# Moving the level exponents of mixer heads 1 to 3 from the vector engine to the GPSIMD queue

A Trainium2 kernel in raw Bass, reviewed for correctness before it was run.

## The reference

~~~python
import jax, jax.numpy as jnp
from jax import lax
import numpy as np
D_MODEL = 1024
BATCH = 1
SEQ = 512
DEPTH = 2
PLE_DIM = 256
FOX_HEADS = 8
FOX_HEAD_DIM = 64
FOX_WIDTH = FOX_HEADS * FOX_HEAD_DIM
HG_HEADS = 4
HG_KEY_DIM = 128
HG_VAL_DIM = 128
HG_WIDTH = HG_HEADS * HG_VAL_DIM
MIX_WIDTH = FOX_WIDTH + HG_WIDTH
IN_COLS = 3 * FOX_WIDTH + FOX_HEADS + 4 * HG_WIDTH
QUERY_BLOCK = 128
HG_CHUNK = 32
PEER_HEADS = 8
PEER_N_KEYS = 128
PEER_N_EXPERTS = PEER_N_KEYS * PEER_N_KEYS
PEER_QUERY_DIM = 256
PEER_HALF_DIM = PEER_QUERY_DIM // 2
PEER_TOPK = 16
PEER_TOKEN_BLOCK = 128
DEEPNORM_ALPHA = (2 * DEPTH) ** 0.25
DEEPNORM_BETA = (8 * DEPTH) ** -0.25
LN_EPS = 1e-5
RMS_EPS = 1e-6
MASK_VALUE = -1e30
LB_FLOOR = 1e-30
kernel_name = 'hybrid_fox_hgrn2_peer_deepnorm'
def layer_norm(x, g, b):
    xf = x.astype(jnp.float32)
    mu = xf.mean(-1, keepdims=True)
    var = jnp.square(xf - mu).mean(-1, keepdims=True)
    return ((xf - mu) * lax.rsqrt(var + LN_EPS) * g + b).astype(x.dtype)
def rms_norm(x, g):
    xf = x.astype(jnp.float32)
    return (xf * lax.rsqrt(jnp.square(xf).mean(-1, keepdims=True) + RMS_EPS) * g).astype(x.dtype)
def fox_attention(q, k, v, log_f):
    T = q.shape[1]
    c = jnp.cumsum(log_f, axis=1).transpose(0, 2, 1)
    scale = FOX_HEAD_DIM ** -0.5
    outs = []
    for blk in range(T // QUERY_BLOCK):
        q0 = blk * QUERY_BLOCK
        q1 = q0 + QUERY_BLOCK
        s = jnp.einsum('bqhd,bkhd->bhqk', q[:, q0:q1], k[:, :q1]).astype(jnp.float32) * scale
        s = s + c[:, :, q0:q1, None] - c[:, :, None, :q1]
        mask = jnp.arange(q1)[None, :] <= jnp.arange(q0, q1)[:, None]
        pr = jax.nn.softmax(jnp.where(mask, s, MASK_VALUE), axis=-1)
        outs.append(jnp.einsum('bhqk,bkhd->bqhd', pr.astype(v.dtype), v[:, :q1]))
    return jnp.concatenate(outs, axis=1)
def hgrn2_chunkwise(q, k, log_f, v):
    B, T, H, dk = q.shape
    dv = v.shape[-1]
    n_chunks = T // HG_CHUNK
    def to_chunks(a):
        return a.reshape(B, n_chunks, HG_CHUNK, H, a.shape[-1]).transpose(1, 0, 3, 2, 4)
    causal = jnp.tril(jnp.ones((HG_CHUNK, HG_CHUNK), dtype=bool))
    def step(S, inp):
        qc, kc, lfc, vc = inp
        b = jnp.cumsum(lfc, axis=2)
        o_inter = jnp.einsum('bhtk,bhkv->bhtv', qc * jnp.exp(b), S)
        diff = b[:, :, :, None, :] - b[:, :, None, :, :]
        decay = jnp.exp(jnp.where(causal[:, :, None], diff, MASK_VALUE))
        A = jnp.einsum('bhtk,bhsk,bhtsk->bhts', qc, kc, decay)
        o_intra = jnp.einsum('bhts,bhsv->bhtv', A, vc)
        b_last = b[:, :, -1:, :]
        S_new = jnp.exp(b_last[:, :, 0, :, None]) * S + jnp.einsum('bhsk,bhsv->bhkv', kc * jnp.exp(b_last - b), vc)
        return S_new, o_inter + o_intra
    S0 = jnp.zeros((B, H, dk, dv), jnp.float32)
    _, o = lax.scan(step, S0, (to_chunks(q), to_chunks(k), to_chunks(log_f), to_chunks(v)))
    return o.transpose(1, 0, 3, 2, 4).reshape(B, T, H, dv)
def hybrid_mixer(h, w_in, fox_fb, fox_norm_g, lower_bound, hg_norm_g, w_out):
    B, T, _ = h.shape
    proj = h @ w_in
    split_at = [int(s) for s in np.cumsum([FOX_WIDTH, FOX_WIDTH, FOX_WIDTH, FOX_HEADS, HG_WIDTH, HG_WIDTH, HG_WIDTH])]
    fq, fk, fv, ff, hq, hf, hi, hg = jnp.split(proj, split_at, axis=-1)
    fq = fq.reshape(B, T, FOX_HEADS, FOX_HEAD_DIM)
    fk = fk.reshape(B, T, FOX_HEADS, FOX_HEAD_DIM)
    fv = fv.reshape(B, T, FOX_HEADS, FOX_HEAD_DIM)
    log_f_fox = jax.nn.log_sigmoid((ff + fox_fb).astype(jnp.float32))
    fox_o = fox_attention(fq, fk, fv, log_f_fox).reshape(B, T, FOX_WIDTH)
    fox_o = rms_norm(fox_o, fox_norm_g)
    z = hf.astype(jnp.float32).reshape(B, T, HG_HEADS, HG_KEY_DIM)
    lb = lower_bound.reshape(HG_HEADS, HG_KEY_DIM)
    log_f_hg = jnp.logaddexp(jnp.log(jnp.maximum(lb, LB_FLOOR)), jnp.log1p(-lb) + jax.nn.log_sigmoid(z))
    k_hg = (1.0 - lb) * jax.nn.sigmoid(-z)
    o_hg = hgrn2_chunkwise(hq.astype(jnp.float32).reshape(B, T, HG_HEADS, HG_KEY_DIM), k_hg, log_f_hg,
                           hi.astype(jnp.float32).reshape(B, T, HG_HEADS, HG_VAL_DIM))
    o_hg = rms_norm(o_hg, hg_norm_g.reshape(HG_HEADS, HG_VAL_DIM)).reshape(B, T, HG_WIDTH)
    o_hg = (o_hg * jax.nn.silu(hg.astype(jnp.float32))).astype(h.dtype)
    return jnp.concatenate([fox_o, o_hg], axis=-1) @ w_out
def peer_ffn(h, wq, keys, u, v):
    B, T, D = h.shape
    xt = h.reshape(-1, PEER_TOKEN_BLOCK, D)
    def block(xb):
        q = (xb @ wq).reshape(PEER_TOKEN_BLOCK, PEER_HEADS, 2, PEER_HALF_DIM)
        s = jnp.einsum('thpd,hpnd->thpn', q, keys).astype(jnp.float32)
        s1, i1 = lax.top_k(s[:, :, 0], PEER_TOPK)
        s2, i2 = lax.top_k(s[:, :, 1], PEER_TOPK)
        cand_s = (s1[..., :, None] + s2[..., None, :]).reshape(PEER_TOKEN_BLOCK, PEER_HEADS, PEER_TOPK * PEER_TOPK)
        cand_i = (i1[..., :, None] * PEER_N_KEYS + i2[..., None, :]).reshape(PEER_TOKEN_BLOCK, PEER_HEADS, PEER_TOPK * PEER_TOPK)
        top_s, pos = lax.top_k(cand_s, PEER_TOPK)
        idx = jnp.take_along_axis(cand_i, pos, axis=-1)
        gate = jax.nn.softmax(top_s, axis=-1)
        act = jax.nn.gelu(jnp.einsum('thkd,td->thk', u[idx], xb).astype(jnp.float32), approximate=False)
        return jnp.einsum('thk,thkd->td', (gate * act).astype(xb.dtype), v[idx])
    return lax.map(block, xt).reshape(B, T, D)
def setup_inputs(seed: int = 0) -> dict:
    key = jax.random.key(seed)
    ks = jax.random.split(key, 24)
    def nrm(k, shape, std):
        return std * jax.random.normal(k, shape, jnp.float32)
    beta = DEEPNORM_BETA
    col_scale = jnp.concatenate([
        jnp.ones((2 * FOX_WIDTH,), jnp.float32),
        jnp.full((FOX_WIDTH,), beta, jnp.float32),
        jnp.ones((FOX_HEADS + 2 * HG_WIDTH,), jnp.float32),
        jnp.full((HG_WIDTH,), beta, jnp.float32),
        jnp.ones((HG_WIDTH,), jnp.float32)])
    return {
        'x': nrm(ks[0], (BATCH, SEQ, D_MODEL), 1.0),
        'p': nrm(ks[1], (DEPTH, BATCH, SEQ, PLE_DIM), 1.0),
        'emb_ln_g': 1.0 + nrm(ks[2], (D_MODEL,), 0.02),
        'emb_ln_b': nrm(ks[3], (D_MODEL,), 0.02),
        'w_in': nrm(ks[4], (DEPTH, D_MODEL, IN_COLS), D_MODEL ** -0.5) * col_scale,
        'fox_fb': 1.0 + nrm(ks[5], (DEPTH, FOX_HEADS), 0.5),
        'fox_norm_g': 1.0 + nrm(ks[6], (DEPTH, FOX_WIDTH), 0.02),
        'hg_lb_logits': nrm(ks[7], (DEPTH, HG_HEADS * HG_KEY_DIM), 0.5),
        'hg_norm_g': 1.0 + nrm(ks[8], (DEPTH, HG_WIDTH), 0.02),
        'w_out': nrm(ks[9], (DEPTH, MIX_WIDTH, D_MODEL), beta * MIX_WIDTH ** -0.5),
        'ln1_g': 1.0 + nrm(ks[10], (DEPTH, D_MODEL), 0.02),
        'ln1_b': nrm(ks[11], (DEPTH, D_MODEL), 0.02),
        'peer_wq': nrm(ks[12], (DEPTH, D_MODEL, PEER_HEADS * PEER_QUERY_DIM), D_MODEL ** -0.5),
        'peer_keys': nrm(ks[13], (DEPTH, PEER_HEADS, 2, PEER_N_KEYS, PEER_HALF_DIM), PEER_HALF_DIM ** -0.5),
        'peer_u': nrm(ks[14], (DEPTH, PEER_N_EXPERTS, D_MODEL), D_MODEL ** -0.5),
        'peer_v': nrm(ks[15], (DEPTH, PEER_N_EXPERTS, D_MODEL), beta * PEER_HEADS ** -0.5),
        'ple_gate_w': nrm(ks[16], (DEPTH, D_MODEL, D_MODEL), D_MODEL ** -0.5),
        'ple_w': nrm(ks[17], (DEPTH, PLE_DIM, D_MODEL), beta * PLE_DIM ** -0.5),
        'ln2_g': 1.0 + nrm(ks[18], (DEPTH, D_MODEL), 0.02),
        'ln2_b': nrm(ks[19], (DEPTH, D_MODEL), 0.02),
    }
def reference(x, p, emb_ln_g, emb_ln_b, w_in, fox_fb, fox_norm_g, hg_lb_logits, hg_norm_g, w_out,
              ln1_g, ln1_b, peer_wq, peer_keys, peer_u, peer_v, ple_gate_w, ple_w, ln2_g, ln2_b):
    lb_probs = jax.nn.softmax(hg_lb_logits.astype(jnp.float32), axis=0)
    lower_bounds = jnp.cumsum(lb_probs, axis=0) - lb_probs[:1]
    h = layer_norm(x, emb_ln_g, emb_ln_b)
    for i in range(DEPTH):
        mix = hybrid_mixer(h, w_in[i], fox_fb[i], fox_norm_g[i], lower_bounds[i], hg_norm_g[i], w_out[i])
        h = layer_norm(DEEPNORM_ALPHA * h + mix, ln1_g[i], ln1_b[i])
        ffn = peer_ffn(h, peer_wq[i], peer_keys[i], peer_u[i], peer_v[i])
        ple = jax.nn.sigmoid(h @ ple_gate_w[i]) * (p[i] @ ple_w[i])
        h = layer_norm(DEEPNORM_ALPHA * h + ffn + ple, ln2_g[i], ln2_b[i])
    return h
_drawn_inputs = setup_inputs
def setup_inputs(seed=0):
    import zlib
    import numpy as np
    out = dict(_drawn_inputs(seed))
    spreads = {}
    factors = {'fox_norm_g': 5.213, 'hg_norm_g': 7.826}
    for name, (base, spread) in spreads.items():
        noise = np.random.default_rng([zlib.crc32(name.encode()), seed]).standard_normal(out[name].shape)
        drawn = base * np.exp(spread * noise) if base else spread * noise
        out[name] = __import__('jax').numpy.asarray(drawn.astype(out[name].dtype))
    for name, factor in factors.items():
        out[name] = (out[name] * factor).astype(out[name].dtype)
    return out
~~~

## The kernel before

This version passed the check below.

Parts that the change does not touch are left out, as marked.

~~~python
from contextlib import ExitStack
import concourse.bass as bass
from concourse import mybir
P = 128
T = 512
D = 1024
NT = T // P
NC = D // P
FH, FD = 8, 64
FW = FH * FD
HH, HD = 4, 128
HW = HH * HD
IN_COLS = 3 * FW + FH + 4 * HW
PH, NK, TOPK = 8, 128, 16
NE = NK * NK
SLOTS = PH * TOPK
PLE = 256
BANKS = 8
PANEL = 512
KC = NC // 2
RING = 4
GROUP = 4
UPANELS = NK // GROUP
CHUNK = 4
TB = P // 4
DT = T - P
BLOCKS = DT // TB
PAIR = 2
NG = DT // CHUNK
FIRST_CHUNK = 26
TURNS = {FIRST_CHUNK - 4: 1, FIRST_CHUNK + 28: 2, FIRST_CHUNK + 60: 3}
EARLY_DOTS = 2
LATE_DOTS = 6
DOTS = [EARLY_DOTS]
for chunk_ in range(NK - FIRST_CHUNK):
    DOTS.append(min(DOTS[-1] + 1 + (chunk_ >= 58 and chunk_ % 2 == 0), SLOTS - LATE_DOTS))
FIRST_GATHER = 11
ADDED = [max(0, (tile_ - LATE_DOTS) * SLOTS // (NK - 1 - LATE_DOTS)) for tile_ in range(NK)]
UBUF, VBUF = 5, 8
URING, VRING = 3, 4
ABANKS, GBANKS, IOTA_BANK = (4, 5, 0), (1, 2), 3
PLE_BANKS = (1, 2, 0, 5, 3, 6, 4, 7)
WSLOTS = 4
TILE_SLOTS = 4
LEVELS = 8
MASKED = 6
LOW_ROW = 32
STAIR = [TOPK // (a + 1) for a in range(TOPK)]
CAND = sum(STAIR)
LN_EPS, RMS_EPS, LB_FLOOR, MASK = 1e-5, 1e-6, 1e-30, -1e30
LN_SPLIT = 2.0 ** 60
ALU = mybir.AluOpType
ACT = mybir.ActivationFunctionType
# ... lines 54 to 57 left out
AX_X = mybir.AxisListType.X
# ... lines 59 to 61 left out
def build(nc, x, pT, emb_g, emb_b, w_in, fox_fb, fox_g, lbl, hg_g, w_out, ln1_g, ln1_b,
          wq, keysT, u, v, u_rows, v_rows, gate_w, ple_w, ln2_g, ln2_b, consts, out):
    DEPTH = w_in.shape[0]
    ALPHA = (2 * DEPTH) ** 0.25
    SCALE = FD ** -0.5
    act_dram = nc.dram_tensor("act_scratch", (DEPTH, UPANELS, P, GROUP * DT), F32).ap()
    gate_dram = nc.dram_tensor("gate_scratch", (DEPTH, BLOCKS, P, NK, TB), F32).ap()
    c0 = 3 * FW + FH
    MIXER_PANELS = [(w_in, c0 + HW), (w_in, c0), (w_in, c0 + 3 * HW), (w_in, c0 + 2 * HW),
                    (w_in, 0), (w_in, FW), (w_in, 2 * FW), (w_out, 0), (w_out, PANEL)] + \
                   [(wq, PANEL * j) for j in range(4)]
    GATE_PANELS = [(gate_w, 0), (gate_w, PANEL)]
    K_U = 1 + 2 * len(MIXER_PANELS)
    K_GATE = K_U
    LOADS = K_GATE + 2 * len(GATE_PANELS)
    S_GATE = 2 + KC * (K_U - 1)
    SPLITS = S_GATE + KC * 2 * len(GATE_PANELS)
    S_WQ = 2 + 2 * KC * (len(MIXER_PANELS) - 4)
    with ExitStack() as ctx:
        def sb(name, shape, dt=F32):
            return ctx.enter_context(nc.sbuf_tensor(name, shape, dt))
        names = []
        def sig(name, per_layer, before=0):
            s = Signal(ctx.enter_context(nc.semaphore(name)), per_layer, before)
            names.append((name, s))
            return s
        ps = ctx.enter_context(nc.psum_tensor("ps", [P, BANKS, 512], F32))
        h = sb("h", [P, NT, D])
        with ExitStack() as shared:
            hT_hi, hT_lo = (shared.enter_context(nc.sbuf_tensor(n, [P, NC, T], F32R)) for n in ("hT_hi", "hT_lo"))
# ... lines 92 to 98 left out
        def half(name, n):
            return shared.enter_context(nc.sbuf_tensor(name, [P, n], F32R))
# ... lines 101 to 116 left out
        negc_parts = sb("negc_parts", [FD + LOW_ROW + FH, T], F32R)
        negc_hi, negc_lo = ([negc_parts[r:r + FH, :] for r in (at, FD + at)] for at in (0, LOW_ROW))
        head_row = sb("head_row", [FD + LOW_ROW + FH, FH], F32R)
        ff_bias = sb("ff_bias", [FH, 1])
# ... lines 121 to 127 left out
        reset = cst[:, 384 + MASKED * P:384 + MASKED * P + T]
        zeros = reset[:, 0:1].to_broadcast([P, PANEL])
        ident_b, cmask_b = cb[:, 0:128], cb[:, 128:256]
        def part(at, *shape):
            n = 1
            for s in shape:
                n *= s
            ap = arena[:, at:at + n]
            if len(shape) == 2:
                return ap.rearrange("p (a b) -> p a b", b=shape[1])
# ... lines 138 to 166 left out
        wgt0 = part(12160, SLOTS)
        gmat = arena[:, 12288:20480].rearrange("p (b i t) -> p b i t", b=2, i=NK)
        def wact(q):
            return part((23552, 0, 3072, 20480)[q % WSLOTS] if q else 6144, GROUP, DT)
        def gin(q):
            return part((6144, 1536, 4608, 22016)[q % WSLOTS] if q else 20480, BLOCKS, GROUP, TB)
        def group(q):
            return (q + UPANELS - 1) % UPANELS
        def landed(q):
            return (q - 1) % WSLOTS, 16 * ((q - 1) // WSLOTS + 1)
        u_rows_in = [part(24576, D), lng[:, 0, :], lng[:, 1, :], ng[:].rearrange("p a d -> p (a d)"),
                     pTs[:].rearrange("p a t -> p (a t)")]
        v_rows_in = [rows_mem[:, k, :] for k in range(VBUF)]
        def zed_pieces(hd):
            if hd % 2:
                return [rows_mem[:, 0:2, :].rearrange("p a (l t) -> p (a l) t", t=T),
                        rows_mem[:, 2:4, :].rearrange("p a (l t) -> p (a l) t", t=T)[:, 0:3]]
            return [lng[:].rearrange("p a (l t) -> p (a l) t", t=T),
                    pTs[:], part(6144, 1, T)]
        def zed(hd, lev):
            return [piece[:, k, :] for piece in zed_pieces(hd) for k in range(piece.shape[1])][lev - 1]
        LOW, HIGH = range(1, 5), range(5, LEVELS)
        EXP_LEVELS = {1: (1, 2), 2: (3, 4, 5), 3: (6, 7)}
        ple_rows = rows_mem[:, 5:7, :]
        pT_rows = rows_mem[:, 7, :].rearrange("p (c t) -> p c t", t=T)
        ple_gate = lng[:].rearrange("p a (b n) -> p (a b) n", n=512)
        cand_s = work[:, 0:PH * CAND].rearrange("p (h c) -> p h c", c=CAND)
        cand_i = work[:, 400:400 + PH * CAND].rearrange("p (h c) -> p h c", c=CAND)
        pick = work[:, 800:800 + TOPK * CAND].rearrange("p (k c) -> p k c", c=CAND)
        exp_u = work[:, 1600:1856].bitcast(U32).rearrange("p (a s) -> p a s", a=2)
        top_u = work[:, 1856:1920].bitcast(U32).rearrange("p (a k) -> p a k", k=TOPK)
        probs = work[:, 0:1024].rearrange("p (a n) -> p a n", a=2)
        probsT = work[:, 1024:2048].rearrange("p (a n) -> p a n", a=2)
        AT = rows_mem[:, 4, 0:4 * P].rearrange("p (a g n) -> p a g n", a=2, n=P)
        ffw = work[0:FH, 0:3 * T].rearrange("p (a t) -> p a t", a=3)
        negc = ffw[:, 1, :]
        nmax = sb("nmax", [P, 2])
        psum_p = sb("psum_p", [P, 4])
        rinv = sb("rinv", [P, 2])
        smax = sb("smax", [P, 2])
        state = sb("state", [P, HH, HD])
        spare = state[:].rearrange("p h d -> p (h d)").bitcast(BF16)
        ple_part = [work[:, 1088:1600], state[:].rearrange("p h d -> p (h d)"), part(8192, 512), pTs[:, 0, :],
# ... lines 210 to 267 left out
        d_exp = sig("d_exp", 1)
        hdec_ready = sig("hdec_ready", 1)
        qk_ready = sig("qk_ready", 12)
        v_ready = sig("v_ready", 8)
        hg_sig = sig("hg_sig", NT)
        silu_ready = sig("silu_ready", NT)
        NS = FH * NT
# ... lines 275 to 281 left out
        NH = HH * NT
        lev_ready = sig("lev_ready", 2 * HH)
        lev_exp = sig("lev_exp", 2 * HH)
        z_ready = sig("z_ready", HH)
        rinv_ready = sig("rinv_ready", NS)
        gains_read = sig("gains_read", 1)
        squares = sig("squares", 1 + NH)
        a_done = sig("a_done", NH)
        at_ready = sig("at_ready", MASKED * NH)
        o_done = sig("o_done", HH * NT)
# ... lines 292 to 373 left out
        G_PROJ = G_T1 + NC
        G_T2 = 0
        G_OUT = G_T2 + NC
        G_T3 = G_OUT + 8
        G_Q = G_T3 + NC
        Q_AT, S_AT = (0, 4, 12, 20), (8, 16, 24, 28)
# ... lines 380 to 390 left out
        def _(sp):
# ... lines 392 to 396 left out
            for layer in range(0, DEPTH):
# ... lines 398 to 421 left out
                for k in range(2, LOADS):
                    if k == 17:
                        sp.wait_ge(scored.sem, layer * scored.per_layer + 1)
                        pr.mark(sp.dma_start(ple_rows, ple_w[at].rearrange("l (c p) n -> p (l c) n", p=P)), ple_in, 16)
                        pr.mark(sp.dma_start(pT_rows, pT[at].rearrange("l (c p) t -> p (l c) t", p=P)), ple_in, 16)
                        sp.wait_ge(a_done.sem, layer * a_done.per_layer + NH)
                        for n, a in enumerate((ln1_g, ln1_b)):
                            pr.mark(sp.dma_start(lng[:, n, :], row(a)), ln1_in, 16)
# ... lines 430 to 452 left out
        def _(pe):
            pe.wait_ge(const_in.sem, 16)
            pe.wait_ge(casts.sem, casts.before)
            for layer in range(0, DEPTH):
# ... lines 457 to 554 left out
                def level_products(j):
# ... lines 556 to 558 left out
                    if j >= 1:
                        pe.wait_ge(at_ready.sem, layer * at_ready.per_layer + MASKED * j)
                    def level(lev):
                        return zed(hd, lev)[:, toks]
                    for lev in range(MASKED):
# ... lines 564 to 572 left out
                def decay_turn(j):
                    hd, i = j // NT, j % NT
                    up = hd * (NT - 1) + i
                    if up >= 1:
                        pe.wait_ge(state_ready.sem, layer * state_ready.per_layer + up)
                    pr.mark(nc.tensor.transpose(decay_bank[:, 0:P], kd[:, hd, i * P:(i + 1) * P], ident), kd_turned)
                def hg_outputs(j):
# ... lines 580 to 584 left out
                    if i > 0:
                        pe.wait_ge(state_ready.sem, layer * state_ready.per_layer + up)
                        nc.tensor.matmul(hg_o_bank[:, 0:HD], qe[:, hd, i * P:(i + 1) * P], state[:, hd, :],
                                         start=True, stop=False)
# ... lines 589 to 593 left out
                def state_update(j):
                    hd, i = j // NT, j % NT
                    up = hd * (NT - 1) + i
                    pe.wait_ge(kdT_ready.sem, layer * kdT_ready.per_layer + up + 1)
                    pr.mark(nc.tensor.matmul(decay_bank[:, 0:HD], kdT[:, up % 2, :], hi[:, i, hd * HD:(hd + 1) * HD],
                                             start=True, stop=True), u_done)
# ... lines 600 to 622 left out
                PLE_FREED = [at_ready, at_ready, probs_ready, probs_ready, state_ready, probsT_ready, o_out, fox_out]
# ... lines 624 to 671 left out
                for j in range(NK):
# ... lines 673 to 691 left out
                    if 0 <= j - FIRST_CHUNK < NG:
# ... lines 693 to 696 left out
                        if j - 1 in TURNS or j - 5 in TURNS:
                            pe.wait_ge(tab_ready.sem, layer * tab_ready.per_layer + sum(turn_ < j for turn_ in TURNS))
                        for c in range(CHUNK):
                            mm = nc.tensor.matmul(g_bank(k)[:, c * NK:(c + 1) * NK],
# ... lines 701 to 716 left out
        def _(act):
# ... lines 718 to 721 left out
            for layer in range(0, DEPTH):
# ... lines 723 to 752 left out
                pr.mark(last, d_exp)
                def level_exps(hd, levels):
                    act.wait_ge(lev_ready.sem, layer * lev_ready.per_layer + 2 * hd + (1 if levels[-1] in LOW else 2))
                    for lev in levels:
                        last = nc.scalar.activation(zed(hd, lev), zed(hd, lev), ACT.Exp)
                        if lev in (LOW[-1], HIGH[-1]):
                            pr.mark(last, lev_exp)
                act.wait_ge(lev_ready.sem, layer * lev_ready.per_layer + 2)
                for piece in zed_pieces(0):
                    last = nc.scalar.activation(piece, piece, ACT.Exp)
                pr.mark(last, lev_exp, 2)
                act.wait_ge(hdec_ready.sem, layer * hdec_ready.per_layer + 1)
                for k, dst in enumerate((fqT, fkT)):
                    for m in range(4):
# ... lines 767 to 789 left out
                def decay_copy(j):
                    hd, i = j // NT, j % NT
                    up = hd * (NT - 1) + i
                    act.wait_ge(kd_turned.sem, layer * kd_turned.per_layer + up + 1)
                    if up >= 2:
                        act.wait_ge(u_done.sem, layer * u_done.per_layer + up - 1)
                    pr.mark(nc.scalar.copy(kdT[:, up % 2, :], decay_bank[:, 0:P]), kdT_ready)
                def hg_copy(j):
# ... lines 798 to 875 left out
                def activations(j):
                    n, g = j // GROUP, j % GROUP
                    if g % PAIR == 0 and n > 0:
                        act.wait_ge(act_out[g // PAIR].sem, layer * act_out[g // PAIR].per_layer + 16 * n)
                    pr.mark(nc.scalar.activation(gact[:, g, :], a_bank(j)[:, 0:DT], ACT.Gelu), gelu_done)
                    if g % PAIR == PAIR - 1 and n < UPANELS - 1:
                        act.wait_ge(gelu_done.sem, layer * gelu_done.per_layer + j + 1)
                        g0 = g - PAIR + 1
# ... lines 884 to 886 left out
                def keep_gates(k):
                    b_, at_ = k // 8, k % 8 * CHUNK
                    if k % 8 == 0 and b_ >= 2:
                        act.wait_ge(g_out[b_ % 2].sem, layer * g_out[b_ % 2].per_layer + 16 * (b_ // 2))
                        act.wait_ge(last_gates.sem, layer * last_gates.per_layer + b_ - 1)
# ... lines 892 to 932 left out
                EXPONENTIALS = {14: 1, FIRST_CHUNK + 11: 2, FIRST_CHUNK + 51: 3}
# ... lines 934 to 964 left out
                for j in range(NK):
# ... lines 966 to 973 left out
                    if j == LATE_DOTS:
                        act.wait_ge(dotted.sem, layer * dotted.per_layer + SLOTS)
                        pr.mark(nc.scalar.activation(wgt0, act0, ACT.Gelu), gelu0_done)
                    if j % GROUP == 2 and j > 2 and j // GROUP + WSLOTS - 1 < UPANELS:
                        act.wait_ge(w_lo_ready.sem, layer * w_lo_ready.per_layer + j // GROUP * GROUP)
                        fetch(j // GROUP + WSLOTS - 1)
                root(4, rstd[:])
        @block.gpsimd
        def _(pool):
            pool.wait_ge(const_in.sem, 16)
            pool.sem_inc(ring_used.sem, ring_used.before)
            for layer in range(0, DEPTH):
                pr = Program(pool, layer)
                def split(src, n, e):
                    at = slice(e % RING * PANEL, e % RING * PANEL + PANEL)
                    pool.wait_ge(ring_used.sem, layer * SPLITS + n)
                    r_hi, r_lo = (ring_hi, ring_lo) if e < S_WQ else (ring2_hi, ring2_lo)
                    nc.gpsimd.tensor_tensor(r_hi[:, at], src, zeros, ALU.subtract).then_inc(ring_hi_ready.sem, 1)
                    pool.wait_ge(ring_hi_ready.sem, layer * SPLITS + n)
                    nc.gpsimd.tensor_tensor(r_lo[:, at], src, r_hi[:, at].bitcast(F32),
                                            ALU.subtract).then_inc(ring_lo_ready.sem, 1)
                def split_panels(first, end, k0, n0):
                    for j in range(first, end):
                        for r in range(2):
                            slot = panel_in[(k0 + r) % 2]
                            pool.wait_ge(slot.sem, layer * slot.per_layer + j * 16 + 16 * ((k0 + r) // 2 + 1))
                            for c in range(KC):
                                split(panel[:, (k0 + r) % 2, c * PANEL:(c + 1) * PANEL],
                                      j * (2 * KC) + (n0 + r * KC + c + 1), j * (2 * KC) + n0 + r * KC + c)
                pool.wait_ge(h_ready.sem, layer * h_ready.per_layer + h_ready.before)
                pool.wait_ge(panel_in[0].sem, layer * panel_in[0].per_layer + 16)
                for e in range(2):
                    split(panel[:, 0, e * PANEL:(e + 1) * PANEL], e + 1, e)
                split_panels(0, 7, 1, 2)
                pool.wait_ge(turned.sem, layer * turned.per_layer + 2 * NC)
                split_panels(7, len(MIXER_PANELS), 1, 2)
                split_panels(0, len(GATE_PANELS), K_GATE, S_GATE)
                def gather(rows, dst, s, landed):
                    pr.mark(nc.gpsimd.indirect_dma_start(
                        out=dst, out_offset=None, in_=rows,
                        in_offset=bass.IndirectOffsetOnAxis(ap=idx0[:, s:s + 1], axis=0)), landed, 16)
                def gather_u(s):
                    if s >= UBUF:
                        pool.wait_ge(dotted.sem, layer * dotted.per_layer + s - UBUF + 1)
                    gather(u_rows, u_rows_in[s % UBUF], s, u_row_in[s % UBUF])
                def gather_v(s):
                    if s >= VBUF:
                        pool.wait_ge(rows_added.sem, layer * rows_added.per_layer + s - VBUF + 1)
                    gather(v_rows, v_rows_in[s % VBUF], s, v_row_in[s % VBUF])
                sent = 0
                for j in range(NK):
                    pool.wait_ge(u_hi_ready.sem, layer * u_hi_ready.per_layer + j + 1)
                    pr.mark(nc.gpsimd.tensor_tensor(u_lo[:, j % URING].rearrange("p c n -> p (c n)"), u_tile(j),
                                                    u_hi[:, j % URING].rearrange("p c n -> p (c n)").bitcast(F32),
                                                    ALU.subtract), u_lo_ready)
                    if j == FIRST_GATHER:
                        pool.wait_ge(acc_init.sem, layer * acc_init.per_layer + 8)
                        pool.wait_ge(idx_ready.sem, layer * idx_ready.per_layer + 1)
                    while sent < min(j + 1 - FIRST_GATHER if sent < UBUF else SLOTS, UBUF + (DOTS[j - 1 - FIRST_CHUNK] if j > FIRST_CHUNK else 0),
                                     SLOTS - 1):
# ... lines 1034 to 1037 left out
                def v_lo_part(j):
                    if j % 2:
                        pool.wait_ge(v_hi_ready.sem, layer * v_hi_ready.per_layer + j + 1)
                        pr.mark(nc.gpsimd.tensor_tensor(v_lo[:, j % VRING], v_tile(j), v_hi[:, j % VRING].bitcast(F32),
                                                        ALU.subtract), v_lo_odd)
                v_lo_part(1)
                gather_u(SLOTS - 1)
                v_lo_part(3)
                pool.wait_ge(a_full.sem, layer * a_full.per_layer + NK)
                sent = 0
                for j in range(1, NK):
# ... lines 1049 to 1056 left out
        def _(dve):
# ... lines 1058 to 1062 left out
            def norm(src, step, root, signal):
# ... lines 1064 to 1072 left out
                for i in range(NT):
                    last = nc.vector.tensor_scalar(h[:, i, :], src[:, i, :], mv[:, i, 0:1], rstd[:, i:i + 1],
                                                   ALU.subtract, ALU.mult)
                step(last)
                for pair in range(0, NT, 2):
# ... lines 1078 to 1086 left out
            for k in range(DEPTH):
                last = nc.vector.tensor_tensor(lb_in[:, k, :], lb_in[:, k, :], lb_t[:, 0, :], ALU.subtract)
            last.then_inc(lb_shift.sem, 1)
            dve.wait_ge(lb_exp.sem, 1)
# ... lines 1091 to 1101 left out
            for k in range(DEPTH):
                last = nc.vector.tensor_tensor(lb_all[:, k, :], lb_all[:, k, :], lb_t[:, 0, :], ALU.subtract)
            first(last)
            first(nc.vector.memset(negc_parts[:].bitcast(F32), 0.0))
# ... lines 1106 to 1119 left out
            for layer in range(0, DEPTH):
# ... lines 1121 to 1126 left out
                def turn(g0, n):
                    for c in range(NC):
                        dve.wait_ge(hT_hi_ready.sem, layer * hT_hi_ready.per_layer + n * NC + c + 1)
                        pr.mark(nc.vector.tensor_tensor(hT_lo[:, c, :], bank(g0 + c), hT_hi[:, c, :].bitcast(F32),
                                                        ALU.subtract), hT_lo_ready)
                lb_now = lb_all[:, bass.ds(layer, 1), :].rearrange("p a h -> p (a h)")
                nc.vector.tensor_scalar(lb[:, 0, :], lb_now, LB_FLOOR, None, ALU.max)
# ... lines 1134 to 1145 left out
                step(nc.vector.scalar_tensor_tensor(out=ffw[:, 2, :], in0=ffw[:, 0, :], scalar=0.0, in1=ffw[:, 1, :],
                                                    op0=ALU.min, op1=ALU.subtract))
                step(nc.vector.memset(ffw[:, 1, :], 1.0))
                step(nc.vector.tensor_tensor_scan(out=ffw[:, 0, :], data0=ffw[:, 1, :], data1=ffw[:, 2, :],
# ... lines 1150 to 1152 left out
                step(nc.vector.tensor_copy(negc_hi[0], negc))
                for low in negc_lo:
                    last = nc.vector.tensor_tensor(low, negc, negc_hi[0].bitcast(F32), ALU.subtract)
                pr.mark(last, negc_ready)
                dve.wait_ge(hf_exp.sem, layer * hf_exp.per_layer + HH)
# ... lines 1158 to 1164 left out
                    last = nc.vector.tensor_scalar(gt[0][:, m, :], gt[0][:, m, :], lb[:, 0, m:m + 1], None, ALU.add)
                step(last)
                nc.vector.tensor_scalar(gt[1], gt[0], 1.0 / LN_SPLIT, None, ALU.max)
                pr.mark(nc.vector.tensor_scalar(gt[2], gt[0], LN_SPLIT, 1.0, ALU.mult, ALU.min), f_ready)
                dve.wait_ge(f_log.sem, layer * f_log.per_layer + 1)
                step(nc.vector.tensor_tensor(gt[1], gt[1], gt[2], ALU.add))
                for m in range(HH):
                    last = nc.vector.tensor_tensor_scan(out=b[:, m, :], data0=reset, data1=gt[1][:, m, :],
                                                        initial=0.0, op0=ALU.mult, op1=ALU.add)
                pr.mark(last, b_ready)
                for i in range(NT):
                    dve.wait_ge(hg_sig.sem, layer * hg_sig.per_layer + i + 1)
                    pr.mark(nc.vector.tensor_tensor(silu[:, i, :], silu[:, i, :], bank(G_PROJ + 9 + i), ALU.mult),
                            silu_ready)
                dve.wait_ge(b_exp.sem, layer * b_exp.per_layer + 1)
                step(nc.vector.tensor_copy(eblast[:].rearrange("p (h i) -> p h i", h=HH),
                                           qe.rearrange("p h (i t) -> p h i t", t=P)[:, :, :, P - 1]))
                dve.wait_ge(qk_ready.sem, layer * qk_ready.per_layer + 4)
                nc.vector.tensor_tensor(qe, qe, hqT, ALU.mult)
                dve.wait_ge(d_exp.sem, layer * d_exp.per_layer + 1)
                pr.mark(nc.vector.tensor_tensor(kd, kd, kT, ALU.mult), hdec_ready)
                def exponents(hd, levels):
                    if hd >= 2:
                        dve.wait_ge(a_done.sem, layer * a_done.per_layer + NT * (hd - 1))
                    for lev in levels:
                        m = 2 ** (lev - 1)
                        bb = b[:, hd, :].rearrange("p (g a m) -> p g a m", a=2, m=m)
                        dd = zed(hd, lev).rearrange("p (g a m) -> p g a m", a=2, m=m)
                        mid = bb[:, :, 0, m - 1:m].to_broadcast([P, T // (2 * m), m])
                        nc.vector.tensor_tensor(dd[:, :, 0, :], mid, bb[:, :, 0, :], ALU.subtract)
                        last = nc.vector.tensor_tensor(dd[:, :, 1, :], bb[:, :, 1, :], mid, ALU.subtract)
                    pr.mark(last, lev_ready)
                def times_keys_queries(hd, levels):
                    dve.wait_ge(lev_exp.sem, layer * lev_exp.per_layer + 2 * hd + (1 if levels[-1] in LOW else 2))
                    for lev in levels:
                        m = 2 ** (lev - 1)
                        zz, kk, qq = (x_.rearrange("p (g a m) -> p g a m", a=2, m=m)
                                      for x_ in (zed(hd, lev), kT[:, hd, :], hqT[:, hd, :]))
                        nc.vector.tensor_tensor(zz[:, :, 0, :], zz[:, :, 0, :], kk[:, :, 0, :], ALU.mult)
                        last = nc.vector.tensor_tensor(zz[:, :, 1, :], zz[:, :, 1, :], qq[:, :, 1, :], ALU.mult)
                    if levels[-1] == LEVELS - 1:
                        pr.mark(last, z_ready)
                dve.wait_ge(hdec_ready.sem, layer * hdec_ready.per_layer + 1)
                def values(dst, n):
                    for i in range(NT):
                        product(pr, n + i)
                        pr.mark(nc.vector.tensor_copy(dst[:, i, :], bank(G_PROJ + 1 + n + i)), v_ready)
                exponents(0, LOW)
                values(hi, 12)
                exponents(0, HIGH)
                times_keys_queries(0, range(1, LEVELS))
                values(fv, 24)
                def fox_max(s):
                    n = (head_tile(s)[1] + 1) * P
                    dve.wait_ge(scored.sem, layer * scored.per_layer + s + 1)
                    if s >= 2:
                        dve.wait_ge(probs_ready.sem, layer * probs_ready.per_layer + s - 1)
                        dve.wait_ge(nmax_ready.sem, layer * nmax_ready.per_layer + s - 1)
                    step(nc.vector.tensor_reduce(smax[:, s % 2:s % 2 + 1], fox_s_bank(s)[:, 0:n], AX_X, ALU.max))
                    pr.mark(nc.vector.tensor_scalar(nmax[:, s % 2:s % 2 + 1], smax[:, s % 2:s % 2 + 1], -SCALE, None,
                                                    ALU.mult), nmax_ready)
                def fox_sum(s):
                    dve.wait_ge(probs_ready.sem, layer * probs_ready.per_layer + s + 1)
                    if s >= 2:
                        dve.wait_ge(fox_out.sem, layer * fox_out.per_layer + s - 1)
                    pr.mark(nc.vector.reciprocal(rinv[:, s % 2:s % 2 + 1], psum_p[:, s % 2:s % 2 + 1]), rinv_ready)
                def fox_norm():
                    dve.wait_ge(squares.sem, layer * squares.per_layer + 1 + NH)
                    root(nc.vector.tensor_scalar(fox_ssq[:], fox_ssq[:], 1.0 / FW, RMS_EPS, ALU.mult, ALU.add))
                    step(nc.vector.reciprocal(fox_ssq[:], fox_ssq[:]))
                    dve.wait_ge(gains_in.sem, layer * gains_in.per_layer + 32)
# ... lines 1236 to 1240 left out
                def masked(j):
                    if j >= 2:
                        dve.wait_ge(o_done.sem, layer * o_done.per_layer + j - 1)
                    dve.wait_ge(a_done.sem, layer * a_done.per_layer + j + 1)
                    for k in range(3):
                        for g in range(2):
                            at, got, where = AT[:, j % 2, g, :], level_bank(g)[:, k * P:(k + 1) * P], level_mask[:, 3 * g + k, :]
                            if k == 0:
                                pr.mark(nc.vector.tensor_tensor(at, got, where, ALU.mult), at_ready)
                            else:
                                dve.wait_ge(at_ready.sem, layer * at_ready.per_layer + MASKED * j + 2 * k + g - 1)
                                pr.mark(nc.vector.copy_predicated(at, where.bitcast(U32), got), at_ready)
                def carry(j):
                    hd, i = j // NT, j % NT
                    up = hd * (NT - 1) + i
                    dve.wait_ge(u_done.sem, layer * u_done.per_layer + up + 1)
                    if i == 0:
                        ins = nc.vector.tensor_copy(state[:, hd, :], decay_bank[:, 0:HD])
                    else:
                        dve.wait_ge(state_ready.sem, layer * state_ready.per_layer + up)
                        ins = nc.vector.scalar_tensor_tensor(out=state[:, hd, :], in0=state[:, hd, :],
                                                             scalar=eblast[:, j:j + 1], in1=decay_bank[:, 0:HD],
                                                             op0=ALU.mult, op1=ALU.add)
                    pr.mark(ins, state_ready)
                for j in range(NH + 1):
                    if j < NH:
                        fox_max(2 * j)
                    if j >= 1:
                        fox_sum(2 * j - 1)
                    if j < NH:
                        fox_max(2 * j + 1)
                        masked(j)
                        ahead, turn_ = j // NT + 1, j % NT
                        if ahead < HH and turn_ < 2:
                            exponents(ahead, (LOW, HIGH)[turn_])
                        fox_sum(2 * j)
                        if ahead < HH and turn_ >= 2:
                            times_keys_queries(ahead, (LOW, HIGH)[turn_ - 2])
                    if j >= 1 and (j - 1) % NT < NT - 1:
                        carry(j - 1)
                fox_norm()
                dve.wait_ge(o_out.sem, layer * o_out.per_layer + HH * NT)
                dve.wait_ge(mix_ready.sem, layer * mix_ready.per_layer + 1)
                dve.wait_ge(squares.sem, layer * squares.per_layer + 1 + NH)
                o_hg = mix[:, :, FW:2 * FW]
                root(nc.vector.tensor_scalar(ssq[:], ssq[:], 1.0 / HD, RMS_EPS, ALU.mult, ALU.add))
                step(nc.vector.reciprocal(ssq[:], ssq[:]))
                for i in range(NT):
                    for hd in range(HH):
                        cols = slice(FW + hd * HD, FW + (hd + 1) * HD)
                        last = nc.vector.scalar_tensor_tensor(
                            out=mix[:, i, cols], in0=mix[:, i, cols], scalar=ssq[:, i * HH + hd:i * HH + hd + 1],
                            in1=ng[:, 1, hd * HD:(hd + 1) * HD], op0=ALU.mult, op1=ALU.mult)
                pr.mark(last, gains_read)
                dve.wait_ge(gains_read.sem, layer * gains_read.per_layer + 1)
                pr.mark(nc.vector.tensor_tensor(o_hg, o_hg, silu, ALU.mult), mix_ready)
# ... lines 1297 to 1329 left out
                def routing(i, k):
                    ti = top_i[i % 2].rearrange("p (h a) k -> p h a k", a=2)
                    ts = top[:, i % 2].rearrange("p (h a) k -> p h a k", a=2)
                    if k == 5:
                        step(nc.vector.tensor_scalar(ti[:, :, 0, :], ti[:, :, 0, :], float(NK), None, ALU.mult))
                        off = 0
                        for a in range(8):
                            nb = STAIR[a]
                            for src, dst in ((ts, cand_s), (ti, cand_i)):
                                nc.vector.tensor_tensor(dst[:, :, off:off + nb], src[:, :, 1, 0:nb],
                                                        src[:, :, 0, a:a + 1].to_broadcast([P, PH, nb]), ALU.add)
                            off += nb
                        for src, dst in ((ts, cand_s), (ti, cand_i)):
                            last = nc.vector.tensor_tensor(dst[:, :, off:CAND], src[:, :, 0, 8:TOPK],
                                                           src[:, :, 1, 0:1].to_broadcast([P, PH, 8]), ALU.add)
                        step(last)
                    if k in (6, 7):
# ... lines 1347 to 1357 left out
                    if k == 8:
                        pr.need(routed, pr.mark(nc.vector.tensor_copy(sel_p[:], sel_u[:]), routed))
                        pr.mark(nc.vector.tensor_tensor(gate_e[:], sel_s[:], sel_s[:, :, 0:1]
                                                        .to_broadcast([P, PH, TOPK]), ALU.subtract), sel_shift)
                    if 9 <= k < 17:
                        a = k - 9
                        places = iota_ps if i > 1 else iota
                        step(nc.vector.tensor_tensor(
                            pick, places[:, 0:CAND].rearrange("p (o c) -> p o c", o=1).to_broadcast([P, TOPK, CAND]),
                            sel_p[:, a, :].rearrange("p (k o) -> p k o", o=1).to_broadcast([P, TOPK, CAND]),
                            ALU.is_equal))
                        step(nc.vector.tensor_tensor(
                            pick, pick, cand_i[:, a:a + 1, :].to_broadcast([P, TOPK, CAND]), ALU.mult))
                        step(nc.vector.tensor_reduce(expert[:, a * TOPK:(a + 1) * TOPK], pick, AX_X, ALU.add))
                    if k == 17 and i == 0:
                        pr.mark(nc.vector.tensor_scalar(idx0, expert[:], float(layer * NE), None, ALU.add), idx_ready)
                    if k == 17 and i > 0:
                        step(nc.vector.tensor_copy(exp_u[:, 0, :], expert[:]))
                        step(nc.vector.tensor_scalar(exp_u[:, 1, :], exp_u[:, 0, :], NK - 1, None, ALU.bitwise_and))
# ... lines 1377 to 1381 left out
                    if k == 18:
                        dve.wait_ge(sel_exp.sem, layer * sel_exp.per_layer + i + 1)
                        step(nc.vector.tensor_reduce(gsum[:, 0, :], gate_e[:], AX_X, ALU.add))
                        step(nc.vector.reciprocal(gsum[:, 1, :], gsum[:, 0, :]))
                        to = gate0.rearrange("p (h k) -> p h k", k=TOPK) if i == 0 else gate
                        last = nc.vector.tensor_tensor(to, gate_e[:], gsum[:, 1, :].rearrange("p (h o) -> p h o", o=1)
                                                       .to_broadcast([P, PH, TOPK]), ALU.mult)
                        if i > 0:
                            pr.need(table_ready, pr.mark(last, table_ready))
# ... lines 1391 to 1403 left out
                def one_hots(k):
# ... lines 1405 to 1408 left out
                    for n, hot in enumerate((hot1, hot2)):
                        places = tabT[:, n:n + 1, k * CHUNK:(k + 1) * CHUNK].rearrange("p o c -> p c o")
                        last = nc.vector.tensor_tensor(hot[:, k % 2], iota_ps.rearrange("p (o n) -> p o n", o=1)
                                                       .to_broadcast([P, CHUNK, NK]),
                                                       places.to_broadcast([P, CHUNK, NK]), ALU.is_equal)
                    pr.mark(last, hot_made)
# ... lines 1415 to 1541 left out
def constants():
# ... lines 1543 to 1546 left out
    iota = np.tile(np.arange(P), (P, 1))
# ... lines 1548 to 1556 left out
    starts = np.tile((np.arange(T) % P != 0), (P, 1))
    return np.ascontiguousarray(np.concatenate([ident, causal, iota] + levels + [starts], axis=1).astype(np.float32))
def kernel(**inputs):
# ... lines 1560 to 1582 left out
    for name, val in arrays.items():
        val = np.ascontiguousarray(val)
        feed[f"in_{name}"] = val
        args[name] = nc.dram_tensor(f"in_{name}", val.shape, mybir.dt.from_np(val.dtype), kind="ExternalInput").ap()
    args["out"] = nc.dram_tensor("out_h", (T, D), F32, kind="ExternalOutput").ap()
# ... lines 1588 to 1591 left out
~~~

## The change

The change takes the HGRN2 level-exponent subtractions for heads 1, 2 and 3 off the busy vector engine and gives them to GPSIMD, which is otherwise idle between the split of the seventh mixer panel and the split of `w_out`. A shared helper `exponent_parts` yields the operands, and head 0 stays on the vector engine. GPSIMD waits for `hdec_ready`, waits for `a_done` before it reuses a head's buffer, and marks `lev_ready` twice per head, so the scalar engine's exponentials follow as before.

~~~diff
--- before.py
+++ after.py
@@ -184,8 +184,14 @@
             return [lng[:].rearrange("p a (l t) -> p (a l) t", t=T),
                     pTs[:], part(6144, 1, T)]
         def zed(hd, lev):
             return [piece[:, k, :] for piece in zed_pieces(hd) for k in range(piece.shape[1])][lev - 1]
+        def exponent_parts(hd, lev):
+            m = 2 ** (lev - 1)
+            bb = b[:, hd, :].rearrange("p (g a m) -> p g a m", a=2, m=m)
+            dd = zed(hd, lev).rearrange("p (g a m) -> p g a m", a=2, m=m)
+            mid = bb[:, :, 0, m - 1:m].to_broadcast([P, T // (2 * m), m])
+            return (dd[:, :, 0, :], mid, bb[:, :, 0, :]), (dd[:, :, 1, :], bb[:, :, 1, :], mid)
         LOW, HIGH = range(1, 5), range(5, LEVELS)
         EXP_LEVELS = {1: (1, 2), 2: (3, 4, 5), 3: (6, 7)}
         ple_rows = rows_mem[:, 5:7, :]
         pT_rows = rows_mem[:, 7, :].rearrange("p (c t) -> p c t", t=T)
@@ -1004,8 +1010,17 @@
                 pool.wait_ge(panel_in[0].sem, layer * panel_in[0].per_layer + 16)
                 for e in range(2):
                     split(panel[:, 0, e * PANEL:(e + 1) * PANEL], e + 1, e)
                 split_panels(0, 7, 1, 2)
+                pool.wait_ge(hdec_ready.sem, layer * hdec_ready.per_layer + 1)
+                for hd in range(1, HH):
+                    if hd >= 2:
+                        pool.wait_ge(a_done.sem, layer * a_done.per_layer + NT * (hd - 1))
+                    for lev in range(1, LEVELS):
+                        for to, one, other in exponent_parts(hd, lev):
+                            last = nc.gpsimd.tensor_tensor(to, one, other, ALU.subtract)
+                        if lev in (LOW[-1], HIGH[-1]):
+                            pr.mark(last, lev_ready)
                 pool.wait_ge(turned.sem, layer * turned.per_layer + 2 * NC)
                 split_panels(7, len(MIXER_PANELS), 1, 2)
                 split_panels(0, len(GATE_PANELS), K_GATE, S_GATE)
                 def gather(rows, dst, s, landed):
@@ -1182,18 +1197,13 @@
                 dve.wait_ge(qk_ready.sem, layer * qk_ready.per_layer + 4)
                 nc.vector.tensor_tensor(qe, qe, hqT, ALU.mult)
                 dve.wait_ge(d_exp.sem, layer * d_exp.per_layer + 1)
                 pr.mark(nc.vector.tensor_tensor(kd, kd, kT, ALU.mult), hdec_ready)
-                def exponents(hd, levels):
-                    if hd >= 2:
-                        dve.wait_ge(a_done.sem, layer * a_done.per_layer + NT * (hd - 1))
+                def exponents(levels):
                     for lev in levels:
-                        m = 2 ** (lev - 1)
-                        bb = b[:, hd, :].rearrange("p (g a m) -> p g a m", a=2, m=m)
-                        dd = zed(hd, lev).rearrange("p (g a m) -> p g a m", a=2, m=m)
-                        mid = bb[:, :, 0, m - 1:m].to_broadcast([P, T // (2 * m), m])
-                        nc.vector.tensor_tensor(dd[:, :, 0, :], mid, bb[:, :, 0, :], ALU.subtract)
-                        last = nc.vector.tensor_tensor(dd[:, :, 1, :], bb[:, :, 1, :], mid, ALU.subtract)
+                        (up, at, low), (down, at2, high) = exponent_parts(0, lev)
+                        nc.vector.tensor_tensor(up, at, low, ALU.subtract)
+                        last = nc.vector.tensor_tensor(down, at2, high, ALU.subtract)
                     pr.mark(last, lev_ready)
                 def times_keys_queries(hd, levels):
                     dve.wait_ge(lev_exp.sem, layer * lev_exp.per_layer + 2 * hd + (1 if levels[-1] in LOW else 2))
                     for lev in levels:
@@ -1208,11 +1218,11 @@
                 def values(dst, n):
                     for i in range(NT):
                         product(pr, n + i)
                         pr.mark(nc.vector.tensor_copy(dst[:, i, :], bank(G_PROJ + 1 + n + i)), v_ready)
-                exponents(0, LOW)
+                exponents(LOW)
                 values(hi, 12)
-                exponents(0, HIGH)
+                exponents(HIGH)
                 times_keys_queries(0, range(1, LEVELS))
                 values(fv, 24)
                 def fox_max(s):
                     n = (head_tile(s)[1] + 1) * P
@@ -1270,10 +1280,8 @@
                     if j < NH:
                         fox_max(2 * j + 1)
                         masked(j)
                         ahead, turn_ = j // NT + 1, j % NT
-                        if ahead < HH and turn_ < 2:
-                            exponents(ahead, (LOW, HIGH)[turn_])
                         fox_sum(2 * j)
                         if ahead < HH and turn_ >= 2:
                             times_keys_queries(ahead, (LOW, HIGH)[turn_ - 2])
                     if j >= 1 and (j - 1) % NT < NT - 1:
~~~

## The check

The check is the build for the chip, then a run in the instruction-level simulator with its race detector on. The run must end, and the outputs must be finite and agree with the reference within bounds. The ways it can end:

A. it passes
B. a data race: two accesses to the same memory (SBUF, PSUM or DRAM) that nothing orders, a PSUM bank conflict among them
C. a semaphore race: a wait that different increments can meet, or an increment or clear that is not ordered with a wait and can change what the wait sees
D. deadlock or hang: instructions wait on each other for ever, whether the build finds the cycle, the simulator stops, or the run times out
E. NaN or inf turns up in an output or on the way
F. wrong values: finite, but they differ from the reference by more than the check allows
G. a read of memory that was never written or still holds another tile's data, or an access out of bounds
H. the build refuses the kernel: no space, an operand or instruction that the hardware rules do not allow, or a check of the builder such as low-precision accumulation
I. the chip stops the program with an error

## The review, before the run

**Arithmetic and shapes.** `exponent_parts` returns `(dd0, mid, bb0)` and `(dd1, bb1, mid)`, and both are subtracted. These are the old operands in the old order. All operands are SBUF, so GPSIMD may read and write them. Safe.

**Reads of `b`.** The last scan writes `b` before `b_ready`. The vector engine marks `hdec_ready` later in its own program, and GPSIMD waits for it. A later reuse of `b` follows head 3's exponentials and `times_keys_queries`. Safe.

**`lev_ready` counts.** The vector engine gives 2 and GPSIMD gives 3 × 2, so 8 = `2 * HH`. Two engines now increment one semaphore, and `hdec_ready` precedes both of head 0's marks. Taken alone, a GPSIMD mark could therefore meet the scalar engine's `lev_ready ... + 2` in place of head 0's HIGH mark.
- The ring appears to close this. GPSIMD's last split before the new code is e = 6·8 + 2 + 7 = 57, waiting on `ring_used` at 58.
- With `RING = 4` credited at the start, PE must have consumed entries 0 to 53, so it has begun the `fv` panel (50 to 57).
- `fv` products 24–27 take the PSUM banks of `fq` products 16–19, eight groups earlier. The scalar engine copies those out only after passing `lev_ready + 2`.
- The order is indirect but real, if the hidden PE code guards banks as the visible code suggests.

**Heads 2 and 3.** Head 2 reuses head 0's `lng`, `pTs` and `part(6144, 1, T)` after `a_done` 4. Head 3 reuses head 1's rows after `a_done` 8. These are the old thresholds. Safe.

**Deadlock.** GPSIMD waits on `a_done` before the `w_out` splits. Those splits already waited for `turned` at `2 * NC`, after the mixer. Head 2 needs only head 0's products and head 3 only head 1's. No cycle.

**Head 1's destination: the least trusted place.** `zed(1, lev)` is `rows_mem[:, 0:4]`, and `hd = 1` has no buffer guard beyond `hdec_ready`. Formerly the first write to it came at j = 0 of the vector loop. That was after `values(fv, 24)` had waited for products 24 to 27 and after `scored` and `a_done`. Program order thus placed it after every projection. That order is now gone.

`rows_mem` is very probably not private memory:
- It is 8 × 1024 floats, exactly `hT_hi` plus `hT_lo` (2 × 8 × 512). Those two are allocated inside their own `with ExitStack() as shared`, which lets later tensors take the space.
- The `ple_rows` load into `rows_mem[:, 5:7]` waits for `scored` + 1, when PE has finished projecting.
- The `gather_v` loop, which fills `rows_mem`, starts only after `a_full` reaches `NK`, when PE has finished with `hT` against `u`.
- `h`, `hT`, `arena`, `panel`, `work` and the small buffers come to about 50,000 floats. The usable 208 KiB is 53,248, so a private 8192 does not fit.

With `rows_mem` over `hT`, levels 1 to 4 land on `hT_hi` chunks 0 to 3 and levels 5 to 7 on chunks 4 to 6. When GPSIMD leaves split 57, only ring entries up to 53 are known to be consumed. Entries 54 to 57 still have to be multiplied by `hT` chunks 4 to 7 for `fv`. `hdec_ready` comes before `values(hi, 12)`, so it says nothing about `fv`. No wait orders GPSIMD's writes of levels 5 to 7 after PE's reads of chunks 4 to 6.

If `rows_mem` lay over the split ring instead, entries 54 to 57 would be exposed in the same way. The missing guard would be a wait on the last `fv` product, or on `scored`.

The data stay finite under this overlap, so NaN is unlikely. Wrong `fv` values are possible, but the race detector should speak first.

Chances: A 0.13, B 0.70, C 0.08, D 0.02, E 0.01, F 0.03, G 0.01, H 0.02, I 0.00.

Forecast: B

## The result

The version failed with a data race.

~~~text
RaceCondition: Single-core race (core 0)
WRITE(rows_mem) without proper synchronization with prior op READ(hT_hi) which is PE instruction #683, but this WRITE is only synchronized with PE instructions through #680.
Prior Instruction I-2006 :  PE Matmult out=[dt.float32@ps_set+512:[[4096, 128], [1, 512]]] in=[dt.float32r@ring_hi_set+1024:[[2048, 128], [1, 512]], dt.float32r@hT_hi_set+2048:[[4096, 128], [1, 128]]] start_tensor_calc=False stop_tensor_calc=False tile_size=(128, 128) tile_position=(0, 0) 
Current Instruction I-25422 :  PL TensorTensor out=[dt.float32@rows_mem_set+2048:[[8192, 128], [32, 16], [1, 16]]] in=[dt.float32@arena_set+11791:[[25600, 128], [32, 16], [0, 16]], dt.float32@arena_set+11776:[[25600, 128], [32, 16], [1, 16]]] op=AluOpType.subtract 
  Fil
~~~

## The repair

A later version passed the same check. Against the failing version:

~~~diff
--- before.py
+++ after.py
@@ -1005,19 +1005,19 @@
                             pool.wait_ge(slot.sem, layer * slot.per_layer + j * 16 + 16 * ((k0 + r) // 2 + 1))
                             for c in range(KC):
                                 split(panel[:, (k0 + r) % 2, c * PANEL:(c + 1) * PANEL],
                                       j * (2 * KC) + (n0 + r * KC + c + 1), j * (2 * KC) + n0 + r * KC + c)
                 pool.wait_ge(h_ready.sem, layer * h_ready.per_layer + h_ready.before)
                 pool.wait_ge(panel_in[0].sem, layer * panel_in[0].per_layer + 16)
                 for e in range(2):
                     split(panel[:, 0, e * PANEL:(e + 1) * PANEL], e + 1, e)
                 split_panels(0, 7, 1, 2)
-                pool.wait_ge(hdec_ready.sem, layer * hdec_ready.per_layer + 1)
+                pool.wait_ge(v_ready.sem, layer * v_ready.per_layer + 8)
                 for hd in range(1, HH):
                     if hd >= 2:
                         pool.wait_ge(a_done.sem, layer * a_done.per_layer + NT * (hd - 1))
                     for lev in range(1, LEVELS):
                         for to, one, other in exponent_parts(hd, lev):
                             last = nc.gpsimd.tensor_tensor(to, one, other, ALU.subtract)
                         if lev in (LOW[-1], HIGH[-1]):
                             pr.mark(last, lev_ready)
                 pool.wait_ge(turned.sem, layer * turned.per_layer + 2 * NC)
~~~

## Why

**The fault.** GPSIMD writes head 1's exponents into memory from which TensorE may still be reading the transposed hidden state for the `fv` projection. The only wait that the new code puts in front of head 1 is `pool.wait_ge(hdec_ready.sem, layer * hdec_ready.per_layer + 1)`, because the `a_done` wait starts at `hd >= 2`.

**The destination.** `zed(1, lev)` lies in `rows_mem[:, 0:4]`, at float offset 512 × (lev − 1). The tool reports `WRITE(rows_mem)` against `READ(hT_hi)`, so the two tensors share bytes. `hT_hi` is allocated inside `with ExitStack() as shared`, so its space can be given out again. The two accesses have the same offset, +2048, inside their own tensors, which fits a common base. On that base, levels 1 to 7 cover chunks 0 to 6 of `hT_hi`.

**The write in the message.** Its runs of 16 with a step of 32 give m = 16, which is level 5. Its inputs start at arena 11791 and 11776, a difference of m − 1 = 15. This is `mid` minus the first halves, the first of the level's two subtractions.

**The read in the message.**
- `hT_hi_set+2048` with 128 columns is chunk 4, token tile 0.
- `ring_hi_set+1024` is ring slot 2.
- The `fv` panel is index 6, so its ring entries are 6 × 8 + 2 = 50 to 57. Chunk 4 is entry 54, and 54 % 4 = 2.

**Why level 5 is the first to trip.** GPSIMD's last split before the new code is entry 57, which waits for a `ring_used` count of 58. With four initial credits (`RING = 4`; the value of `ring_used.before` is not printed), this shows entries 0 to 53 consumed. Those include `fv` chunks 0 to 3, which lie under levels 1 to 4. Entry 54 is the first unproven read, and level 5 is the first write over it. This agrees with "only synchronized with PE instructions through #680" against a read at #683.

`hdec_ready` adds nothing here. The vector engine marks it on `kd` times `kT`, before `values(hi, 12)` and long before `values(fv, 24)`.

Before the change, the vector engine wrote head 1's exponents in its main loop, after `values(fv, 24)` in its own program. That order protected `hT_hi`. Moving the work to another queue dropped it.

**The repair.** One line changes: the wait becomes `v_ready` at 8. `v_ready` gets four marks from `values(hi, 12)` and four from `values(fv, 24)`. Each mark sits on a copy that follows `product(pr, n + i)`. The eighth therefore means that the last `fv` product has finished, and with it the reads of `hT_hi` for the `w_in` projections. This is a real order between reader and writer, so it cures the race; the later version passed.

The new wait also covers what the old one gave. The vector engine waits for `hdec_ready` before it calls `values`.

It also settles another point. `times_keys_queries(0, range(1, LEVELS))` waits for head 0's exponentials before `values(fv, 24)`. GPSIMD's first `lev_ready` mark therefore now comes after the scalar engine has passed its wait for 2.

**Not settled.** The printed run stops at the data race. It does not show whether the two engines' marks on `lev_ready` would have been reported next, or whether any output value would have been wrong.

## On a chip

The architecture overview page says that engines run independently and that unsynchronised access to the same memory is a real hazard, so the missing order exists on a chip as well. If GPSIMD got there first, TensorE would multiply exponents in place of values in `hT_hi` chunks 4 to 6 and `fv` would be wrong, and nothing in the printed code would stop it. No run shown tells whether the timing would let that happen.

## The review in hindsight

The review named the fault and the letter. The deciding step was to ask what had protected head 1's buffer before the move: "Program order thus placed it after every projection. That order is now gone."

It then had to find whose memory `rows_mem` was, with the allocation left out. It inferred the overlap with `hT` from four things: the 8192-float size, the `shared` stack, the waits that other users of `rows_mem` make on `scored` and `a_full`, and a count of SBUF that left no room for a private 8192 floats. The tool message confirmed `hT_hi`.

Its ring count also held. "Entries 54 to 57 still have to be multiplied by `hT` chunks 4 to 7 for `fv`" fits the reported read: slot 2, chunk 4, against level 5. It exposed chunks 4 to 6 and rightly left levels 1 to 4 out.

One of its two proposed guards, a wait on the last `fv` product, is in substance what the repair does through `v_ready`. Its argument that `lev_ready` was safe rested on PE code it could not see. It said so, and the run shown does not settle it.

## What to carry to other kernels

When work moves from one engine's queue to another, list every order that the old place gave through program order, for its outputs as well as its inputs, and see that a wait covers each one that the moved accesses still need; one wait can cover several. A wait that shows the inputs ready does not by itself show that the destination is free. Where tensors may share memory, find the earlier readers and writers of the bytes under the destination, on every engine, and check that the new write waits on signals that come after those accesses complete. A ring's credit wait by itself proves only entries up to the ring depth back, so it leaves the newest entries unproven.
